# Expert phase: schedule of the short item's down projection on the tensor engine, and the release of the down-weight buffers

A Trainium2 kernel in raw Bass, reviewed for correctness before it was run.

## The reference

~~~python
import math
import jax, jax.numpy as jnp
from jax import lax
import numpy as np
D_MODEL = 1024
BATCH = 1
SEQ = 1024
DEPTH = 1
DEC_BATCH = 8
DEC_SEQ = 4
PAST_LEN = 8192
PAGE_SIZE = 128
D_A = D_MODEL // 2
H_A = 4
DK = D_A // H_A
DV = D_A // H_A
D_B = D_MODEL - D_A
POOL_WINDOWS = (2, 4, 8, 16)
POOL_GROUP = D_B // len(POOL_WINDOWS)
POOL_HIST = max(POOL_WINDOWS) - 1
D_MIX = D_A + D_B
D_IN = 4 * D_A + D_B
CHUNK = 64
N_EXPERTS = 32
TOP_K = 4
D_FF = 1024
SWIGLU_LIMIT = 7.0
SWIGLU_ALPHA = 1.702
EPS = 1e-6
kernel_name = "hymba_hgrn2_pool_moe_adaln_step"
def rmsnorm(x, w):
    xf = x.astype(jnp.float32)
    y = xf * lax.rsqrt(jnp.mean(xf * xf, axis=-1, keepdims=True) + EPS) * w.astype(jnp.float32)
    return y.astype(x.dtype)
def hgrn2_mix(q, f_pre, i, g, lb, head_norm, S0):
    f32 = jnp.float32
    Bn, T, _ = q.shape
    f = lb.astype(f32) + (1.0 - lb.astype(f32)) * jax.nn.sigmoid(f_pre.astype(f32))
    logf = jnp.log(f)
    k = 1.0 - f
    qa = jax.nn.silu(q.astype(f32))
    def heads(a):
        return a.reshape(Bn, T, H_A, -1).transpose(0, 2, 1, 3)
    qh, kh, gh, vh = heads(qa), heads(k), heads(logf), heads(i.astype(f32))
    C = min(CHUNK, T)
    n = -(-T // C)
    pad = n * C - T
    def chunks(a):
        a = jnp.pad(a, ((0, 0), (0, 0), (0, pad), (0, 0)))
        return a.reshape(Bn, H_A, n, C, a.shape[-1]).transpose(2, 0, 1, 3, 4)
    mask = jnp.tril(jnp.ones((C, C), dtype=bool))[:, :, None]
    def step(S, inp):
        qc, kc, vc, gc = inp
        b = jnp.cumsum(gc, axis=2)
        o_inter = jnp.einsum('bhtk,bhkv->bhtv', qc * jnp.exp(b), S)
        diff = b[:, :, :, None, :] - b[:, :, None, :, :]
        decay = jnp.exp(jnp.where(mask, diff, -jnp.inf))
        A = jnp.einsum('bhtk,bhsk,bhtsk->bhts', qc, kc, decay)
        o = o_inter + jnp.einsum('bhts,bhsv->bhtv', A, vc)
        b_last = b[:, :, -1:, :]
        S_new = jnp.exp(b_last[:, :, 0, :, None]) * S + jnp.einsum(
            'bhsk,bhsv->bhkv', kc * jnp.exp(b_last - b), vc)
        return S_new, o
    S, o = lax.scan(step, S0.astype(f32), (chunks(qh), chunks(kh), chunks(vh), chunks(gh)))
    o = o.transpose(1, 2, 0, 3, 4).reshape(Bn, H_A, n * C, DV)[:, :, :T]
    o = o * lax.rsqrt(jnp.mean(o * o, axis=-1, keepdims=True) + EPS) * head_norm.astype(f32)[None, :, None, :]
    o = o.transpose(0, 2, 1, 3).reshape(Bn, T, D_A) * jax.nn.silu(g.astype(f32))
    return o.astype(q.dtype), S
def pool_mix(v, hist, start, w_pool, pool_scale):
    f32 = jnp.float32
    T = v.shape[1]
    full = jnp.concatenate([hist.astype(v.dtype), v], axis=1)
    cs = jnp.pad(jnp.cumsum(full.astype(f32), axis=1), ((0, 0), (1, 0), (0, 0)))
    pos = start + jnp.arange(T) + 1
    outs = []
    for gi, w in enumerate(POOL_WINDOWS):
        ch = slice(gi * POOL_GROUP, (gi + 1) * POOL_GROUP)
        s = cs[:, POOL_HIST + 1:POOL_HIST + 1 + T, ch] - cs[:, POOL_HIST + 1 - w:POOL_HIST + 1 - w + T, ch]
        cnt = jnp.minimum(pos, w).astype(f32)[None, :, None]
        d = s / cnt - v[:, :, ch].astype(f32)
        outs.append(jnp.einsum('btc,cd->btd', d, w_pool[gi].astype(f32)))
    y = jnp.concatenate(outs, axis=-1) * pool_scale.astype(f32)
    return y.astype(v.dtype), full[:, -POOL_HIST:]
def moe(h, w_router, b_router, w_gu, b_gu, w_down, b_down):
    shp = h.shape
    hf = h.reshape(-1, shp[-1])
    n = hf.shape[0]
    logits = (hf @ w_router + b_router).astype(jnp.float32)
    top_val, top_idx = lax.top_k(logits, TOP_K)
    probs = jax.nn.softmax(top_val, axis=-1)
    flat_e = top_idx.reshape(-1)
    flat_tok = jnp.arange(n * TOP_K) // TOP_K
    order = jnp.argsort(flat_e)
    e_sorted = flat_e[order]
    tok_sorted = flat_tok[order]
    group_sizes = jnp.bincount(flat_e, length=N_EXPERTS).astype(jnp.int32)
    xs = hf[tok_sorted]
    gu = lax.ragged_dot(xs, w_gu, group_sizes) + b_gu[e_sorted]
    gate = jnp.minimum(gu[:, :D_FF], SWIGLU_LIMIT)
    up = jnp.clip(gu[:, D_FF:], -SWIGLU_LIMIT, SWIGLU_LIMIT)
    act = gate * jax.nn.sigmoid(SWIGLU_ALPHA * gate) * (up + 1.0)
    out = lax.ragged_dot(act.astype(w_down.dtype), w_down, group_sizes) + b_down[e_sorted]
    out = out * probs.reshape(-1)[order][:, None].astype(out.dtype)
    y = jax.ops.segment_sum(out, tok_sorted, num_segments=n)
    return y.reshape(shp).astype(h.dtype)
def layer(x, c, S0, hist, start, lb, w_ada, b_ada, norm1, norm2, w_in, hgrn_norm,
          w_pool, pool_scale, w_out, w_router, b_router, w_gu, b_gu, w_down, b_down):
    mod = (jax.nn.silu(c) @ w_ada + b_ada)[:, None, :]
    sh1, sc1, g1, sh2, sc2, g2 = jnp.split(mod, 6, axis=-1)
    h = rmsnorm(x, norm1) * (1 + sc1) + sh1
    u = h @ w_in
    q, f_pre, i, g, v = jnp.split(u, [D_A, 2 * D_A, 3 * D_A, 4 * D_A], axis=-1)
    o_a, S = hgrn2_mix(q, f_pre, i, g, lb, hgrn_norm, S0)
    o_b, new_hist = pool_mix(v, hist, start, w_pool, pool_scale)
    mix = jnp.concatenate([o_a, o_b], axis=-1) @ w_out
    x = x + g1 * mix
    h2 = rmsnorm(x, norm2) * (1 + sc2) + sh2
    x = x + g2 * moe(h2, w_router, b_router, w_gu, b_gu, w_down, b_down)
    return x, S, new_hist
def setup_inputs(seed: int = 0) -> dict:
    key = jax.random.key(seed)
    ks = jax.random.split(key, 24)
    f32 = jnp.float32
    nrm = lambda k, shp, s: jax.random.normal(k, shp, f32) * s
    return {
        "x_prompt": nrm(ks[0], (BATCH, SEQ, D_MODEL), 1.0),
        "x_sample": nrm(ks[1], (DEC_BATCH, DEC_SEQ, D_MODEL), 1.0),
        "state_hgrn": nrm(ks[2], (DEPTH, DEC_BATCH, H_A, DK, DV), 0.5),
        "state_pool": nrm(ks[3], (DEPTH, DEC_BATCH, POOL_HIST, D_B), 1.0),
        "c_prompt": nrm(ks[4], (BATCH, D_MODEL), 1.0),
        "c_sample": nrm(ks[5], (DEC_BATCH, D_MODEL), 1.0),
        "w_ada": nrm(ks[6], (DEPTH, D_MODEL, 6 * D_MODEL), 0.5 * D_MODEL ** -0.5),
        "b_ada": nrm(ks[7], (DEPTH, 6 * D_MODEL), 0.02),
        "norm1": 1.0 + nrm(ks[8], (DEPTH, D_MODEL), 0.02),
        "norm2": 1.0 + nrm(ks[9], (DEPTH, D_MODEL), 0.02),
        "w_in": nrm(ks[10], (DEPTH, D_MODEL, D_IN), D_MODEL ** -0.5),
        "lower_bounds": nrm(ks[11], (DEPTH + 1, D_A), 0.5),
        "hgrn_norm": 1.0 + nrm(ks[12], (DEPTH, H_A, DV), 0.02),
        "w_pool": nrm(ks[13], (DEPTH, len(POOL_WINDOWS), POOL_GROUP, POOL_GROUP), POOL_GROUP ** -0.5),
        "pool_scale": 1.0 + nrm(ks[14], (DEPTH, D_B), 0.1),
        "w_out": nrm(ks[15], (DEPTH, D_MIX, D_MODEL), D_MIX ** -0.5),
        "w_router": nrm(ks[16], (DEPTH, D_MODEL, N_EXPERTS), D_MODEL ** -0.5),
        "b_router": nrm(ks[17], (DEPTH, N_EXPERTS), 0.01),
        "w_gu": nrm(ks[18], (DEPTH, N_EXPERTS, D_MODEL, 2 * D_FF), D_MODEL ** -0.5),
        "b_gu": nrm(ks[19], (DEPTH, N_EXPERTS, 2 * D_FF), 0.02),
        "w_down": nrm(ks[20], (DEPTH, N_EXPERTS, D_FF, D_MODEL), D_FF ** -0.5),
        "b_down": nrm(ks[21], (DEPTH, N_EXPERTS, D_MODEL), 0.02),
        "final_norm": 1.0 + nrm(ks[22], (D_MODEL,), 0.02),
    }
def reference(x_prompt, x_sample, state_hgrn, state_pool, c_prompt, c_sample, w_ada, b_ada,
              norm1, norm2, w_in, lower_bounds, hgrn_norm, w_pool, pool_scale, w_out,
              w_router, b_router, w_gu, b_gu, w_down, b_down, final_norm):
    lbs = jnp.cumsum(jax.nn.softmax(lower_bounds.astype(jnp.float32), axis=0), axis=0)
    yp, ys = x_prompt, x_sample
    S0_prompt = jnp.zeros((x_prompt.shape[0], H_A, DK, DV), jnp.float32)
    hist_prompt = jnp.zeros((x_prompt.shape[0], POOL_HIST, D_B), x_prompt.dtype)
    Sp_l, Hp_l, Ss_l, Hs_l = [], [], [], []
    for l in range(DEPTH):
        params = (w_ada[l], b_ada[l], norm1[l], norm2[l], w_in[l], hgrn_norm[l], w_pool[l],
                  pool_scale[l], w_out[l], w_router[l], b_router[l], w_gu[l], b_gu[l],
                  w_down[l], b_down[l])
        yp, Sp, Hp = layer(yp, c_prompt, S0_prompt, hist_prompt, 0, lbs[l], *params)
        ys, Ss, Hs = layer(ys, c_sample, state_hgrn[l], state_pool[l], PAST_LEN, lbs[l], *params)
        Sp_l.append(Sp.astype(state_hgrn.dtype))
        Hp_l.append(Hp.astype(state_pool.dtype))
        Ss_l.append(Ss.astype(state_hgrn.dtype))
        Hs_l.append(Hs.astype(state_pool.dtype))
    y_prompt = rmsnorm(yp, final_norm)
    y_sample = rmsnorm(ys, final_norm)
    return (y_prompt, y_sample, jnp.stack(Sp_l), jnp.stack(Hp_l), jnp.stack(Ss_l), jnp.stack(Hs_l))
_drawn_inputs = setup_inputs
def setup_inputs(seed=0):
    import zlib
    import numpy as np
    out = dict(_drawn_inputs(seed))
    spreads = {}
    factors = {'norm1': 3.156,
     'norm2': 3.0,
     'hgrn_norm': 5.531,
     'b_router': 20.056,
     'b_gu': 8.0,
     'b_down': 42.403,
     'final_norm': 7.897}
    for name, (base, spread) in spreads.items():
        noise = np.random.default_rng([zlib.crc32(name.encode()), seed]).standard_normal(out[name].shape)
        drawn = base * np.exp(spread * noise) if base else spread * noise
        out[name] = __import__('jax').numpy.asarray(drawn.astype(out[name].dtype))
    for name, factor in factors.items():
        out[name] = (out[name] * factor).astype(out[name].dtype)
    return out
~~~

## The kernel before

This version passed the check below.

Parts that the change does not touch are left out, as marked.

~~~python
from contextlib import ExitStack
import concourse.bass as bass
from concourse import mybir
F32 = mybir.dt.float32
F32R = mybir.dt.float32r
BF16 = mybir.dt.bfloat16
I32 = mybir.dt.int32
U32 = mybir.dt.uint32
ALU = mybir.AluOpType
ACT = mybir.ActivationFunctionType
AX = mybir.AxisListType.X
P = 128
D = 1024
KT = D // P
H = 4
HW = H * P
D_IN = 4 * HW + HW
WINDOWS = (2, 4, 8, 16)
HIST = max(WINDOWS) - 1
NTOK = 1024
NB, TS = 8, 4
NS = NB * TS
TILES = NTOK // P
NT = NTOK + NS
NC = 1 + NB
MODS = 6
SH1, SC1, G1, SH2, SC2, G2 = range(MODS)
E = 32
TOPK = 4
FF = 1024
FT = FF // P
LIMIT = 7.0
ALPHA = 1.702
EPS = 1e-6
ITEM = P
TAILS = (32, 64)
TAIL = max(TAILS)
PARTS = 3
REGION = 12 * ITEM
SLOTS = E * REGION
GROUP, BLOCK = 6, 36
ITEMS = -(-(E + NT * TOPK // ITEM) // BLOCK) * BLOCK
ROWS = NT + P
IDLE = 1 + len(TAILS)
BLOCKS = (1, 2, 4, 8, 16, 32, 64)
BLOCKS_S = (1, 2)
CHUNKS = TILES // 2
USLOTS = 3
STEPS = 12
AHEAD_ADA = ((0, 7), (1, 3), (1, 7), (2, 3))
AHEAD_MOD = ((1, 1), (1, 5), (2, 1), (2, 5))
TILE_ADA = (0, 1, 4, 6)
TILE_MOD = (2, 3, 5, 6)
class Signals(dict):
# ... lines 55 to 57 left out
    def __missing__(self, name):
        self[name] = self.nc.alloc_semaphore(f"{self.phase}_{name}")
# ... lines 60 to 63 left out
def first_tile(t):
    return isinstance(t, int) and t == 0
def mixing(nc, a, scratch, out, keep):
    s = Signals(nc, "mix")
    with ExitStack() as ctx:
        def sb(name, shape, dt=F32):
            return ctx.enter_context(nc.sbuf_tensor(name, shape, dt))
# ... lines 71 to 95 left out
        RAMP = max(WINDOWS)
# ... lines 97 to 121 left out
        with ExitStack() as early:
            def at_first(name, shape, dt=F32):
                return early.enter_context(nc.sbuf_tensor(name, shape, dt))
# ... lines 125 to 127 left out
        with ExitStack() as ahead:
            def at_ahead(name, shape, dt=F32):
                return ahead.enter_context(nc.sbuf_tensor(name, shape, dt))
# ... lines 131 to 142 left out
        A = sb("A", [P, HW])
        S = sb("S", [P, HW])
# ... lines 145 to 157 left out
        PANELS = [2 * m + half for m in (SC1, SH1, G1, SC2, SH2, G2) for half in range(2)]
        EARLY, BEFORE = 4, 8
# ... lines 160 to 172 left out
        T0, T1, L0, L1, X0, X1, X2, X3 = (ctx.enter_context(nc.psum_tensor(n, [P, 512], F32))
# ... lines 174 to 199 left out
        NV = H * NB * (HIST + TS)
# ... lines 201 to 206 left out
        BLOCKS_FQ = 2 * H * CHUNKS
# ... lines 208 to 222 left out
        def _(sp):
            w_in_view = a["w_in"][0].rearrange("(k p) n -> p k n", p=P)
            ada_view = a["w_ada"][0].rearrange("(k p) n -> p k n", p=P)
            def panel(p):
                j, n = place_of(p), PANELS[p]
                if p >= EARLY:
                    sp.wait_ge(s["ada_mm"], max(p - 1, EARLY))
                    sp.wait_ge(s["modt"], max(p - 1, EARLY))
                sp.dma_start(wada[p], ada_view[:, :, n * 512:(n + 1) * 512]).then_inc(s[f"ada_in{j}"], 16)
                sp.dma_start(bada[j], a["b_ada"][0:1, n * 512:(n + 1) * 512].broadcast_to([NC, 512])).then_inc(s[f"ada_in{j}"], 16)
# ... lines 233 to 395 left out
        LV = len(BLOCKS) + 1
        PRE = 2
        @block.tensor
        def _(pe):
# ... lines 400 to 424 left out
            def block_fq(n):
# ... lines 426 to 432 left out
                for kt in range(KT):
                    if n in (0, H) and kt % 2 == 0:
                        pe.wait_ge(s["fq_hi"], panel * 4 + kt // 2 + 1)
                        pe.wait_ge(s["fq_lo"], panel * 4 + kt // 2 + 1)
# ... lines 437 to 498 left out
            def mix_sample(t, levels):
# ... lines 500 to 509 left out
                last.then_inc(s["o_mm"], 1)
            def states_sample(t, first, end):
                pe.wait_ge(s["kT"], t + 1)
                pe.wait_ge(s["Vz"], 1)
                for j in range(first, end):
                    bank = state_ps[j]
                    if j >= 3:
# ... lines 517 to 542 left out
            def project_out_sample(t):
                pe.wait_ge(s["oT"], t + 1)
                pe.wait_ge(s["pool_y"], t + 1)
                W = D // H
# ... lines 547 to 569 left out
            def tile(t, back):
                for j in range(LV):
                    if j == 1 and back == 2:
                        pe.wait_ge(s["lg"], t - 1)
                    level(t, P, j)
                    if back:
                        if j == 0 and back == 2:
                            pe.wait_ge(s["x1"], t - 1)
                        project_out(t - 1, j)
                    if first_tile(t) and j in TILE_ADA:
                        ada(BEFORE + TILE_ADA.index(j))
                transpose_k(t, P, T0)
# ... lines 582 to 625 left out
            for c in range(CHUNKS):
                for m in range(2 * H):
                    block_fq(c * 2 * H + m)
                    if m == 1 and c < CHUNKS - 1:
                        transpose_h(2 * c + 2, P)
                    if m == 4 and c < CHUNKS - 1:
                        transpose_h(2 * c + 3, P)
                    if m == 6 and c == CHUNKS - 2:
                        transpose_h(TILES, NS)
                    if (c, m) == AHEAD_ADA[0]:
# ... lines 636 to 736 left out
        def _(act):
# ... lines 738 to 756 left out
            def split_weights(panel, units=range(KT // 2)):
                raw = (w_v, w_i)[panel]
                act.wait_ge(s[("w_v_in", "w_i_in")[panel]], 16)
                act.wait_ge(s["ada_mm"], 2 * panel + 2)
                for u in units:
                    act.activation(fq[:, panel, 0, 2 * u:2 * u + 2, :], raw[:, 2 * u:2 * u + 2, :], ACT.Copy).then_inc(s["fq_hi"], 1)
            def high(n, T):
                high_part(n, T)
# ... lines 765 to 781 left out
            def gate_fq(n):
                N = width(n // (2 * H))
# ... lines 784 to 862 left out
            def tile(t, back):
                for i in range(PRE, LV - 1):
                    exps(t, P, i)
                    if back == 2 and i == 4:
                        soften(t - 2, P)
                    if first_tile(t) and i in TILE_MOD:
                        store_mod(BEFORE + TILE_MOD.index(i))
                k_rows(t, P, T0)
# ... lines 871 to 915 left out
            for n in range(BLOCKS_FQ):
                gate_fq(n)
                c, m = n // (2 * H), n % (2 * H)
                if c < CHUNKS - 1 and m in (1, 4):
                    t = 2 * c + (2 if m == 1 else 3)
                    high(t, P)
# ... lines 922 to 983 left out
        def _(dve):
# ... lines 985 to 1023 left out
            def split_weights(panel, units=range(KT // 2)):
                raw = (w_v, w_i)[panel]
                for u in units:
                    dve.wait_ge(s["fq_hi"], panel * 4 + u + 1)
                    cut = slice(2 * u, 2 * u + 2)
                    dve.tensor_tensor(fq[:, panel, 1, cut, :], raw[:, cut, :], fq[:, panel, 0, cut, :].bitcast(F32), ALU.subtract).then_inc(s["fq_lo"], 1)
            def low(n, T):
                dst, at = part_of(n, T)
# ... lines 1032 to 1070 left out
            def levels(t, between=()):
# ... lines 1072 to 1078 left out
                for i in range(PRE, LV - 1):
# ... lines 1080 to 1082 left out
                    for step in between.get(i, ()) if between else ():
                        step()
                    if first_tile(t) and i in TILE_ADA:
                        modulate(BEFORE + TILE_ADA.index(i))
                take(t, P, LV - 2)
# ... lines 1088 to 1125 left out
            def residual_sample():
                W = D // H
# ... lines 1128 to 1162 left out
            def choose(t, T):
                done = t * STEPS
                dve.wait_ge(s["lg"], t + 1)
                dve.sem_inc(s["met"], 1)
                dve.max(top[0:T, :], lg[0:T, :]).then_inc(s["rt"], 1)
                dve.wait_ge(s["rt"], done + 1)
                dve.tensor_scalar(sm[0:T, 0:1], top[0:T, 0:1], -1.0, None, ALU.mult).then_inc(s["nmax"], 1)
# ... lines 1170 to 1280 left out
            for n in range(BLOCKS_FQ):
                gate_fq(n)
                c, m = n // (2 * H), n % (2 * H)
                if c < CHUNKS - 1 and m in (1, 4):
                    t = 2 * c + (2 if m == 1 else 3)
                    low(t, P)
# ... lines 1287 to 1356 left out
            M = ITEMS + 2
# ... lines 1358 to 1364 left out
            for c in range(1, -(-(NT - TAIL) // ITEM)):
# ... lines 1366 to 1370 left out
                dve.wait_ge(s["im0"], step)
            dve.tensor_scalar(im["m"][:, 0:1], im["m"][:, 0:1], 1.0, None, ALU.max).then_inc(s["im0"], 1)
            step += 1
            dve.wait_ge(s["im0"], step)
# ... lines 1375 to 1407 left out
        def _(pool):
            def halves(ap, B):
                w = ap.rearrange("p (j two c) -> p j two c", two=2, c=B)
                return w[:, :, 0, :], w[:, :, 1, :]
            def levels(t, T, blocks, first=0):
                n = H * T
                for i, B in enumerate(blocks, first):
                    if T == P and i == 0:
                        pool.wait_ge(s["k"], t + 1)
                        pool.wait_ge(s["q_in"], t * 16 + 16)
# ... lines 1418 to 1583 left out
            for n in range(BLOCKS_FQ):
                store_fq(n)
                c, m = n // (2 * H), n % (2 * H)
                if c < CHUNKS - 1 and m in (1, 4):
                    store_hT(2 * c + (2 if m == 1 else 3), P)
                if (c, m) == (CHUNKS - 2, 6):
# ... lines 1590 to 1605 left out
            with pool.Fori(2, TILES - 1) as t:
                tile(t, 2)
            t, u, T = TILES - 1, TILES, NS
            keys(u, T)
            levels(t, P, BLOCKS[PRE:4], PRE)
            decay_k(u, T)
            levels(u, T, BLOCKS_S)
            pool.wait_ge(s["sam_mm"], 1)
            pool.memset(w_v[:, 0:2, :], 0.0).then_inc(s["c0"], 1)
            levels(t, P, BLOCKS[4:], 4)
            decay_q(t, P)
            decay_q(u, T)
            pool.wait_ge(s["c0"], done + 2)
            pool.wait_ge(s["qb"], u + 1)
            rows_q = sample["q"].rearrange("p (a c t) -> p a c t", a=2, c=2)
            for j in range(NB):
                last = pool.tensor_copy(Qz[:, :, :, j, j * TS:(j + 1) * TS], rows_q[:, :, :, j * TS:(j + 1) * TS])
            last.then_inc(s["Qz"], 1)
            windows(u, T, NB, vxs)
            gate_norm(u, T)
            list_slots(t - 2, P)
            pool.wait_ge(s["eb"], u + 1)
            pool.wait_ge(s["o_mm"], u + 1)
            for j in range(NB):
                last_of = sample["eb"].rearrange("p (m b t) -> p b m t", m=H, b=NB)[:, j, :, TS - 1:TS]
                pool.tensor_tensor(S0[:, j, :, :], S0[:, j, :, :], last_of.broadcast_to([P, H, P]), ALU.mult).then_inc(s["S_dec"], 1)
            pool.wait_ge(s["sam_mm"], 3)
            pool.wait_ge(s["v"], u + 1)
            for j in range(NB):
                last = pool.tensor_scalar(Vz[:, j, :], sample["v"][0:NS, :], seqmask[:, j:j + 1], 0.0, ALU.mult, ALU.add)
            last.then_inc(s["Vz"], 1)
            listed(t - 2)
            list_slots(t - 1, P)
            listed(t - 1)
            list_slots(t, P)
            list_slots(u, T)
            pool.wait_ge(s["listed"], 64 * (TILES + 1))
    s.clear()
def experts(nc, a, scratch, out, keep):
    s = Signals(nc, "moe")
    GU, GRAINS, RING = 2 * KT, 3 * KT, 8
    ORDER = [(kt, b) for kt in range(4) for b in range(2)] + [(kt, b) for b in range(2) for kt in range(4, KT)]
    TAILED = {6: (0, 1, 2), 11: (3, 4, 5, 6, 7)}
    FREED = [max(ORDER.index((kt, 1)), *(q for q, kts in TAILED.items() if kt in kts)) + 1 for kt in range(KT)]
    DN = KT // 2
    with ExitStack() as ctx:
        def sb(name, shape, dt=F32):
            return ctx.enter_context(nc.sbuf_tensor(name, shape, dt))
        def ps(name):
            return ctx.enter_context(nc.psum_tensor(name, [P, 512], F32))
        raw = [w[:, 2 * c:2 * c + 2, :] for w in (keep["w_out"], keep["spare"]) for c in range(KT // 2)] + [sb(f"raw{c}", [P, 2, 1024]) for c in range(KT, KT + DN)]
        hi = [sb(f"hi{j}", [P, 2, 512], F32R) for j in range(RING)]
        lo = [sb(f"lo{j}", [P, 2, 512], F32R) for j in range(RING)]
        table = sb("table", [1, (ITEMS + 2) * 3], I32)
        identm = keep["ident"]
        bgu = sb("bgu", [P, 2 * FF], BF16)
        eye = sb("eye", [P, E])
        sel = sb("sel", [P, P], BF16)
        idx, idx_u = keep["idx"], keep["idx_u"]
        spark = sb("spark", [1, 2])
        nxt = sb("nxt", [P, 3], I32)
        now = sb("now", [P, 3], I32)
        idx_t = sb("idx_t", [P, 3], I32)
        nxt_t = sb("nxt_t", [P, 3], I32)
        nxt_u = sb("nxt_u", [P, 3], I32)
        now_u = sb("now_u", [P, 3], I32)
        now_t = sb("now_t", [P, 3], I32)
        xg_t = sb("xg_t", [TAIL, D])
        xs_t = sb("xs_t", [P, KT * TAIL])
        xg = sb("xg", [P, D])
        xs = sb("xs", [P, KT, 2, P], F32R)
        sig, pair = sb("sigm", [P, 512]), sb("pair", [P, FF])
        gate, up = pair[:, 0:512], pair[:, 512:1024]
        act1 = sb("actm", [P, FF])
        aT = sb("aT", [P, FT, 2, P], F32R)
        y = act1
        act_t = act1[:, 512:1024]
        pg = [[ps(f"pg{u}{b}") for b in range(2)] for u in range(2)]
        py = [ps("py0"), ps("py1")]
        pt = [ps("pt0"), ps("pt1")]
        block = ctx.enter_context(nc.Block())
        gu_view = a["w_gu"][0].rearrange("e (k p) n -> e k p n", p=P)
        dn_view = a["w_down"][0].rearrange("e (k p) n -> e p k n", p=P)
        ALL = TILES + 1
        tiles = [(t, NS if t == TILES else P) for t in range(ALL)]
        pdense = keep["pdense"]
        late = [raw[c][:, half, :] for c in range(RING // 2, KT + DN) for half in range(2)]
        early = [raw[c][:, half, :] for c in range(RING // 2) for half in range(2)]
        x1 = late[0:ALL]
        gate2, fnorm, gate2_s, bdown = late[ALL], late[ALL + 1], late[ALL + 2], late[ALL + 3]
        bdown_g = early[7]
        acc = late[ALL + 4:] + early
        FIRST = len(late) - ALL - 4
        STACK = 3 * E
# ... lines 1700 to 1729 left out
                    body(i, 0)
                with eng.Else():
                    with eng.If(cls < 2):
                        body(i, TAILS[0])
                    with eng.Else():
                        body(i, TAILS[1])
            rounds(eng, choose)
        def chunk(q):
            return ORDER[q][0] if q < GU else KT + (q - GU) // 2
        def part(T, u):
            return slice(None) if T == TAILS[0] else u
        def per_group(T):
            return T * FF // P
        def aT_t(T):
            return xs_t[:, 0:KT * T].rearrange("p (c t) -> p c t", t=P)
        def grain(q):
            if q < GU:
                return raw[chunk(q)][:, :, ORDER[q][1] * 512:(ORDER[q][1] + 1) * 512]
            return raw[chunk(q)][:, q % 2, :].rearrange("p (u n) -> p u n", u=2)
        def wait_used(eng, i, q):
            if q < GRAINS - 1:
                eng.wait_ge(s["used"], i * (GRAINS - 1) + q + 1)
            else:
                eng.wait_ge(s["y_mm1"], i + 1)
        @block.sync
        def _(sp):
            sp.dma_start(table[:, :], scratch["table"].rearrange("i c -> (i c)").unsqueeze(0)).then_inc(s["table"], 16)
            sp.dma_start(bgu[0:PARTS * E, :], scratch["bias"]).then_inc(s["b_in"], 16)
            for c in range(KT):
                sp.sem_inc(s[f"raw{c}"], 16)
            def load(e, c):
                if c < KT:
                    dst, src = raw[c][:, :, :].rearrange("p u n -> p (u n)"), gu_view[bass.ds(e, 1), c].rearrange("o p n -> (o p) n")
                else:
                    dst, src = raw[c][:, :, :], dn_view[bass.ds(e, 1), :, 2 * (c - KT):2 * (c - KT) + 2, :].rearrange("o p k n -> (o p) k n")
                sp.dma_start(dst, src).then_inc(s[f"raw{c}"], 16)
            sp.wait_ge(s["xg"], 16)
            sp.wait_ge(s["xg_t"], 16)
            for c in range(KT, KT + DN):
                load(0, c)
            sp.wait_ge(s["table"], 16)
            def wait_freed(i, c):
                if c < KT:
                    wait_used(sp, i, FREED[c] - 1)
                else:
                    wait_used(sp, i, GU + 2 * (c - KT) + 1)
            def reload(i, e_next, c):
                wait_freed(i, c)
                load(e_next, c)
            def item(i):
                e_next = field(sp, i + 1, 1, E - 1)
                for c in range(RING // 2):
                    reload(i, e_next, c)
                with sp.If(field(sp, i + 1, 0, IDLE) < IDLE):
                    for c in range(RING // 2, KT + DN):
                        reload(i, e_next, c)
                with sp.Else():
                    for k in range(ALL + 4):
                        if k % 2 == 0:
                            wait_freed(i, RING // 2 + k // 2)
                        rows_of(k)
            def rows_of(k):
                if k < ALL:
                    t, T = tiles[k]
                    sp.dma_start(x1[t][0:T, :], scratch["x1"][t * P:t * P + T, :]).then_inc(s[f"x1{t}"], 16)
                elif k == ALL:
                    sp.dma_start(gate2, scratch["mod"][0:1, G2 * D:].broadcast_to([P, D])).then_inc(s["rows"], 16)
                elif k == ALL + 1:
                    sp.dma_start(fnorm, a["final_norm"].unsqueeze(0).broadcast_to([P, D])).then_inc(s["rows"], 16)
                elif k == ALL + 2:
                    for j in range(NB):
                        sp.dma_start(gate2_s[j * TS:(j + 1) * TS, :], scratch["mod"][1 + j:2 + j, G2 * D:].broadcast_to([TS, D])).then_inc(s["rows_s"], 16)
                elif k == ALL + 3:
                    for g in range(3):
                        sp.dma_start(bdown[g * E:(g + 1) * E, :], a["b_down"][0]).then_inc(s["bdown"], 16)
            each_item(sp, item)
            sp.wait_ge(s["last"], 32)
            for t, T in tiles:
                if t == FIRST:
                    sp.wait_ge(s["act_end"], 1)
                    sp.wait_ge(s["dve_end"], 1)
                sp.dma_start(acc[t][0:T, :], scratch["acc"][t * P:t * P + T, :]).then_inc(s[f"acc{t}"], 16)
            for t, T in tiles:
                sp.wait_ge(s["res"], t + 1)
                dst = out["y_s"].rearrange("b t d -> (b t) d") if t == TILES else out["y_p"][0, t * P:(t + 1) * P, :]
                sp.dma_start(dst, res[t % 3][0:T, :]).then_inc(s[f"out{t % 3}"], 16)
            for j in range(3):
                sp.wait_ge(s[f"out{j}"], 16 * (ALL // 3))
        @block.gpsimd
        def _(pool):
            def load_slots(item):
                first = field(pool, item, 2, SLOTS - ITEM - TAIL)
                pool.dma_start(idx[:, :], scratch["slots"][bass.ds(first, P), :]).then_inc(s["idx"], 16)
                for T, rows in zip(TAILS, (idx_t, idx_u)):
                    for g in range(P // T):
                        pool.dma_start(rows[g * T:(g + 1) * T, :], scratch["slots"][bass.ds(first + P, T), :]).then_inc(s["idx"], 16)
            def gather(item):
                pool.wait_ge(s["idx"], item * 112)
# ... lines 1828 to 1889 left out
        def _(pe):
# ... lines 1891 to 1895 left out
                for c in range(4):
                    last = pe.transpose(bank[:, c * P:(c + 1) * P], xg[:, (half * 4 + c) * P:(half * 4 + c + 1) * P], identm[:, :])
                last.then_inc(s["x_ps"], 1)
            def transpose_act(i, b):
                pe.wait_ge(s["act"], i * 2 + b + 1)
                for c in range(4):
                    last = pe.transpose(pt[0][:, c * P:(c + 1) * P], act1[:, (b * 4 + c) * P:(b * 4 + c + 1) * P], identm[:, :])
                last.then_inc(s["aT_ps"], 1)
            def down_hi(kt, n):
                q = GU + kt
                pe.matmul(py[n][:, :], aT[:, kt, 0, :], hi[q % RING][:, n, :], start=(kt == 0), stop=False)
                pe.matmul(py[n][:, :], aT[:, kt, 0, :], lo[q % RING][:, n, :], start=False, stop=False)
            def down_lo(kt, n):
                return pe.matmul(py[n][:, :], aT[:, kt, 1, :], hi[(GU + kt) % RING][:, n, :], start=False, stop=(kt == KT - 1))
            def tail_rows(i, T):
                pe.wait_ge(s["xg_t"], i * 16 + 16)
                pe.sem_inc(s["met"], 1)
                for kt in range(KT):
                    last = pe.transpose(pt[0][:, kt * T:(kt + 1) * T], xg_t[0:T, kt * P:(kt + 1) * P], identm[0:T, 0:T])
                last.then_inc(s["xt_ps"], 1)
            def tail_bias(T):
                W = per_group(T)
                for u in range(W // 256):
                    for g in range(P // T):
                        pe.matmul(py[u][g * T:(g + 1) * T, :], sel[:, 0:T],
                                  bgu[:, :].rearrange("e (u n) -> e u n", u=2)[:, part(T, u), g * W:(g + 1) * W], start=True, stop=False)
            def tail_up(kt, T):
                W = per_group(T)
                for u in range(W // 256):
                    for g in range(P // T):
                        last = pe.matmul(py[u][g * T:(g + 1) * T, :], xs_t[:, kt * T:(kt + 1) * T], raw[kt][:, part(T, u), g * W:(g + 1) * W],
                                         start=False, stop=(kt == KT - 1))
                return last
            def tail_act(i, T):
                pe.wait_ge(s["act_t"], i + 1)
                for c in range(per_group(T) // P):
                    last = pe.transpose(pg[0][0][:, c * P:(c + 1) * P], act_t[:, c * P:(c + 1) * P], identm[:, :])
                last.then_inc(s["aTt_ps"], 1)
            def tail_down(kt, T):
                W = per_group(T)
                g, c = kt // (W // P), kt % (W // P)
                for n in range(P // T):
                    last = pe.matmul(pg[1][0][n * T:(n + 1) * T, 0:W], aT_t(T)[:, c, g * T:(g + 1) * T],
                                     raw[KT + kt // 2][:, kt % 2, n * W:(n + 1) * W], start=(kt == 0), stop=(kt == KT - 1))
                return last
            def down_tail(i, first, T):
                for c in range(2):
                    pe.wait_ge(s[f"raw{KT + first // 2 + c}"], i * 16 + 16)
                for k in range(4):
                    last = tail_down(first + k, T)
                return last
            HEAD, FOOT = 4, 4
            def bias(i, b):
                if b == 0:
                    pe.wait_ge(s["sel"], i + 1)
                    pe.wait_ge(s["xlo"], i * 2 + 2)
                    pe.wait_ge(s["y_t"], i + 1)
                pe.wait_ge(s["up"], i * 2 + 1 + b)
                for u in range(2):
                    pe.matmul(pg[u][b][:, :], sel[:, :], bgu[:, u * FF + b * 512:u * FF + (b + 1) * 512], start=True, stop=False)
            def up_grain(i, q):
                kt, b = ORDER[q]
                pe.wait_ge(s["lo"], i * GRAINS + q + 1)
                wh, wl = hi[q % RING], lo[q % RING]
                for u in range(2):
                    pe.matmul(pg[u][b][:, :], xs[:, kt, 0, :], wh[:, u, :], start=False, stop=False)
                    pe.matmul(pg[u][b][:, :], xs[:, kt, 0, :], wl[:, u, :], start=False, stop=False)
                for u in range(2):
                    last = pe.matmul(pg[u][b][:, :], xs[:, kt, 1, :], wh[:, u, :], start=False, stop=(kt == KT - 1))
                last.then_inc(s["used"], 1)
            def down_grain(i, kt):
                pe.wait_ge(s["lo"], i * GRAINS + GU + kt + 1)
                for n in range(2):
                    down_hi(kt, n)
                if kt % 4 == 0:
                    pe.wait_ge(s["alo"], i * 2 + kt // 4 + 1)
                for n in range(2):
                    last = down_lo(kt, n)
                last.then_inc(s["used"], 1)
            def head(i):
                for q in range(HEAD):
                    if q < 2:
                        bias(i, q)
                    up_grain(i, q)
            def item(i, tail):
                if tail:
                    tail_rows(i, tail)
                else:
                    for name in ("xt_ps", "gt_mm", "aTt_ps", "yt_mm"):
                        pe.sem_inc(s[name], 1)
                for q in range(HEAD, GU):
                    if tail and q in TAILED:
                        pe.wait_ge(s["lo"], i * GRAINS + q + 1)
                    if tail and q == min(TAILED):
                        pe.wait_ge(s["xt"], i + 1)
                        pe.wait_ge(s["y0"], i + 1)
                        pe.wait_ge(s["y1"], i + 1)
                        pe.sem_inc(s["met"], 1)
                        tail_bias(tail)
                    if tail:
                        for k in TAILED.get(q, ()):
                            last = tail_up(k, tail)
                        if q == GU - 5:
                            last.then_inc(s["gt_mm"], 1)
                    up_grain(i, q)
                transpose_act(i, 0)
                if tail:
                    tail_act(i, tail)
                transpose_rows(i + 1, 0)
                pe.wait_ge(s["aT"], i * 2 + 1)
                pe.wait_ge(s["y0"], i + 1)
                pe.wait_ge(s["y1"], i + 1)
                for kt in range(FOOT):
                    if kt == 2:
                        transpose_act(i, 1)
                    if kt == 3:
                        transpose_rows(i + 1, 1)
                    if tail and kt == 0:
                        pe.wait_ge(s["aT_t"], i + 1)
                        down_tail(i, 0, tail)
                    down_grain(i, kt)
                pe.wait_ge(s["aT"], i * 2 + 2)
                if tail:
                    down_tail(i, FOOT, tail).then_inc(s["yt_mm"], 1)
            def foot(i):
                for kt in range(FOOT, KT - 2):
                    down_grain(i, kt)
                pe.wait_ge(s["lo"], i * GRAINS + GRAINS)
                for n in range(2):
                    for kt in (KT - 2, KT - 1):
                        down_hi(kt, n)
                        last = down_lo(kt, n)
                        if n and kt == KT - 2:
                            last.then_inc(s["used"], 1)
                    last.then_inc(s[f"y_mm{n}"], 1)
            def run_in(count):
                for k in range(count):
                    pe.matmul(pg[k % 2][1][:, 0:P], identm[:, :], identm[:, :], start=True, stop=True)
            run_in(15)
            for half in range(2):
                transpose_rows(0, half, pt[1 - half])
            run_in(10)
            pe.wait_ge(s["b_in"], 16)
            pe.wait_ge(s["table"], 16)
            per_class(pe, item, head, foot)
            for t, T in tiles:
                for g in range(1 if t == TILES else 3):
                    last = pe.matmul(ppT[t // 4][g * E:(g + 1) * E, t % 4 * P:t % 4 * P + T], pdense[0:T, t, :], identm[0:T, 0:T], start=True, stop=True)
                if t % 4 == 3 or t == TILES:
                    last.then_inc(s["pT_ps"], 1)
            def residual_rows(t, T):
                pe.wait_ge(s[f"x1{t}"], 16)
                if t == 0:
                    pe.wait_ge(s["act_end"], 1)
                if t == 1:
                    pe.wait_ge(s["pT"], 3)
                    pe.wait_ge(s["pT_lo"], 2)
                if t == 3:
                    pe.wait_ge(s["dve_end"], 1)
                if t >= 4:
                    pe.wait_ge(s["sum"], t - 3)
                for c in range(2):
                    pe.matmul(z[t % 4][c][0:T, :], identm[0:T, 0:T], x1[t][0:T, c * 512:(c + 1) * 512], start=True, stop=False)
            def bias_rows(t, T):
                if t == 0:
                    pe.wait_ge(s["bd_hi"], 1)
                    pe.wait_ge(s["bd_lo"], 1)
                if t % 4 == 0 and t < TILES:
                    pe.wait_ge(s["pT_lo"], t // 4 + 1)
                for c in range(2):
# ... lines 2066 to 2079 left out
        def _(act):
            def split_hi(i, q):
                act.wait_ge(s[f"raw{chunk(q % GRAINS)}"], (i + q // GRAINS) * 16 + 16)
                if q >= RING:
                    wait_used(act, i, q - RING)
# ... lines 2085 to 2094 left out
            def item(i, tail):
                act.activation(spark[:, 1:2], spark[:, 0:1], ACT.Sigmoid)
                if tail:
                    act.wait_ge(s["xt_ps"], i + 1)
                    act.activation(xs_t[:, 0:KT * tail], pt[0][:, 0:KT * tail], ACT.Copy).then_inc(s["xt"], 1)
                for q in range(RING, GU + 3):
                    split_hi(i, q)
                if not tail:
                    for name in ("xt", "sig_t", "aT_t", "y_t"):
                        act.sem_inc(s[name], 1)
                if tail:
                    act.wait_ge(s["gate_t"], i + 1)
                    act.activation(sig[:, 0:per_group(tail)], gate[:, 0:per_group(tail)], ACT.Sigmoid, scale=ALPHA).then_inc(s["sig_t"], 1)
                squash(i, 0)
                for q in range(GU + 3, GU + 5):
                    split_hi(i, q)
                act_cols(i, 0)
                if tail:
                    act.wait_ge(s["aTt_ps"], i + 1)
                    act.activation(aT_t(tail), pg[0][0][:, 0:per_group(tail)].rearrange("p (c t) -> p c t", t=P), ACT.Copy).then_inc(s["aT_t"], 1)
                squash(i, 1)
                rows_hi(i + 1, 0)
                split_hi(i, GU + 5)
                split_hi(i, GU + 6)
                act_cols(i, 1)
                rows_hi(i + 1, 1)
                split_hi(i, GU + 7)
                if tail:
                    act.wait_ge(s["yt_mm"], i + 1)
                    T, W = tail, per_group(tail)
                    for n in range(P // T):
# ... lines 2126 to 2162 left out
        def _(dve):
# ... lines 2164 to 2170 left out
            def swiglu(i, b):
                wait_used(dve, i, (GU - 4 if b == 0 else GU) - 1)
                if b:
                    dve.wait_ge(s["act"], i * 2 + 1)
# ... lines 2175 to 2177 left out
                dve.tensor_scalar(gate[:, :], pg[0][b][:, :], LIMIT, None, ALU.min).then_inc(s["gate"], 1)
                dve.tensor_scalar(up[:, :], pg[1][b][:, :], -LIMIT, LIMIT, ALU.max, ALU.min).then_inc(s["up"], 1)
                dve.wait_ge(s["sig"], i * 2 + b + 1)
                dve.wait_ge(s["now"], i + 1)
# ... lines 2182 to 2189 left out
            def swiglu_tail(i, T):
                W = per_group(T)
# ... lines 2192 to 2196 left out
                dve.tensor_scalar(gate[:, 0:W], gate_ps, LIMIT, None, ALU.min).then_inc(s["gate_t"], 1)
                dve.tensor_scalar(up[:, 0:W], up_ps, -LIMIT, LIMIT, ALU.max, ALU.min).then_inc(s["up_t"], 1)
                dve.wait_ge(s["sig_t"], i + 1)
                dve.wait_ge(s["now"], i + 1)
# ... lines 2201 to 2214 left out
            def head(i):
                for q in range(RING, GU + 3):
                    split_lo(i, q)
            def item(i, tail):
# ... lines 2219 to 2223 left out
            def foot(i):
                swiglu(i, 0)
                for q in range(GU + 3, GU + 5):
                    split_lo(i, q)
                act_lo(i, 0)
                swiglu(i, 1)
                rows_lo(i + 1, 0)
                split_lo(i, GU + 5)
                split_lo(i, GU + 6)
                act_lo(i, 1)
                rows_lo(i + 1, 1)
                select(i + 1)
                split_lo(i, GU + 7)
                for q in range(RING):
                    split_lo(i, GRAINS + q)
# ... lines 2239 to 2308 left out
def build(nc, a, out):
    def dram(name, shape, dt=F32):
        return nc.dram_tensor(name, shape, dt, kind="Internal").ap()
# ... lines 2312 to 2324 left out
    with ExitStack() as ctx:
        keep = {
            "pdense": ctx.enter_context(nc.sbuf_tensor("pdense", [P, TILES + 1, E], F32)),
            "ident": ctx.enter_context(nc.sbuf_tensor("ident", [P, P], F32)),
            "idx": ctx.enter_context(nc.sbuf_tensor("idx", [P, 3], I32)),
            "idx_u": ctx.enter_context(nc.sbuf_tensor("idx_u", [P, 3], I32)),
        }
        with nc.sbuf_tensor("ada_w", [P, 4, KT, HW], F32) as ada_w:
            keep["ada_w"] = ada_w
        with nc.sbuf_tensor("fq", [P, 2, 2, KT, HW], F32R) as fq:
            keep["fq"] = fq
        for name in ("w_out", "spare"):
            keep[name] = ctx.enter_context(nc.sbuf_tensor(name, [P, KT, D], F32))
        mixing(nc, a, scratch, out, keep)
        experts(nc, a, scratch, out, keep)
OUTPUTS = {
# ... lines 2341 to 2343 left out
def kernel(**inputs):
# ... lines 2345 to 2349 left out
    for name, value in inputs.items():
        arrays["in_" + name] = np.ascontiguousarray(value)
        a[name] = nc.dram_tensor("in_" + name, arrays["in_" + name].shape, F32, kind="ExternalInput").ap()
    out = {name: nc.dram_tensor("out_" + name, shape, F32, kind="ExternalOutput").ap() for name, shape in OUTPUTS.items()}
# ... lines 2354 to 2357 left out
~~~

## The change

The down projection of an item's short tail used to run in two halves, one before the first down grain and one after the fourth. The change runs all eight of its K steps in one stretch after the fourth grain, so that the main path's down grains start without waiting for `aT_t`, the copy of the tail's transposed activation. `FOOT` moves up to the scope of `experts`, and `wait_freed` uses it, so that a down-weight buffer is reloaded only once the tail has read it too.

~~~diff
--- before.py
+++ after.py
@@ -1647,8 +1647,9 @@
     ORDER = [(kt, b) for kt in range(4) for b in range(2)] + [(kt, b) for b in range(2) for kt in range(4, KT)]
     TAILED = {6: (0, 1, 2), 11: (3, 4, 5, 6, 7)}
     FREED = [max(ORDER.index((kt, 1)), *(q for q, kts in TAILED.items() if kt in kts)) + 1 for kt in range(KT)]
     DN = KT // 2
+    FOOT = 4
     with ExitStack() as ctx:
         def sb(name, shape, dt=F32):
             return ctx.enter_context(nc.sbuf_tensor(name, shape, dt))
         def ps(name):
@@ -1771,9 +1772,9 @@
             def wait_freed(i, c):
                 if c < KT:
                     wait_used(sp, i, FREED[c] - 1)
                 else:
-                    wait_used(sp, i, GU + 2 * (c - KT) + 1)
+                    wait_used(sp, i, GU + max(FOOT, 2 * (c - KT) + 1))
             def reload(i, e_next, c):
                 wait_freed(i, c)
                 load(e_next, c)
             def item(i):
@@ -1937,15 +1938,15 @@
                 for n in range(P // T):
                     last = pe.matmul(pg[1][0][n * T:(n + 1) * T, 0:W], aT_t(T)[:, c, g * T:(g + 1) * T],
                                      raw[KT + kt // 2][:, kt % 2, n * W:(n + 1) * W], start=(kt == 0), stop=(kt == KT - 1))
                 return last
-            def down_tail(i, first, T):
-                for c in range(2):
-                    pe.wait_ge(s[f"raw{KT + first // 2 + c}"], i * 16 + 16)
-                for k in range(4):
-                    last = tail_down(first + k, T)
+            def down_tail(i, T):
+                for c in range(DN):
+                    pe.wait_ge(s[f"raw{KT + c}"], i * 16 + 16)
+                for k in range(KT):
+                    last = tail_down(k, T)
                 return last
-            HEAD, FOOT = 4, 4
+            HEAD = 4
             def bias(i, b):
                 if b == 0:
                     pe.wait_ge(s["sel"], i + 1)
                     pe.wait_ge(s["xlo"], i * 2 + 2)
@@ -2009,15 +2010,13 @@
                     if kt == 2:
                         transpose_act(i, 1)
                     if kt == 3:
                         transpose_rows(i + 1, 1)
-                    if tail and kt == 0:
-                        pe.wait_ge(s["aT_t"], i + 1)
-                        down_tail(i, 0, tail)
                     down_grain(i, kt)
                 pe.wait_ge(s["aT"], i * 2 + 2)
                 if tail:
-                    down_tail(i, FOOT, tail).then_inc(s["yt_mm"], 1)
+                    pe.wait_ge(s["aT_t"], i + 1)
+                    down_tail(i, tail).then_inc(s["yt_mm"], 1)
             def foot(i):
                 for kt in range(FOOT, KT - 2):
                     down_grain(i, kt)
                 pe.wait_ge(s["lo"], i * GRAINS + GRAINS)
~~~

## The check

The check is the build for the chip, then a run in the instruction-level simulator with its race detector on. The run must end, and the outputs must be finite and agree with the reference within bounds. The ways it can end:

A. it passes
B. a data race: two accesses to the same memory (SBUF, PSUM or DRAM) that nothing orders, a PSUM bank conflict among them
C. a semaphore race: a wait that different increments can meet, or an increment or clear that is not ordered with a wait and can change what the wait sees
D. deadlock or hang: instructions wait on each other for ever, whether the build finds the cycle, the simulator stops, or the run times out
E. NaN or inf turns up in an output or on the way
F. wrong values: finite, but they differ from the reference by more than the check allows
G. a read of memory that was never written or still holds another tile's data, or an access out of bounds
H. the build refuses the kernel: no space, an operand or instruction that the hardware rules do not allow, or a check of the builder such as low-precision accumulation
I. the chip stops the program with an error

## The review, before the run

**Reload of the down weights (`raw[KT]` to `raw[KT+3]`), the riskiest part.** The sync queue writes them. The split code on the scalar and vector engines reads them, and so does `tail_down` on the tensor engine.
- The tail's reads of K steps 0 to 3 now come after down grain 3, so the old thresholds (`GU + 1`, `GU + 3`) would let chunks 8 and 9 be overwritten too early.
- The new line is `wait_used(sp, i, GU + max(FOOT, 2 * (c - KT) + 1))`. It gives grains 20, 20, 21 and 23 for chunks 8 to 11.
- Grain 20 is `down_grain(i, 4)`, the first of `foot(i)`, which the tensor engine issues after `down_tail(i, tail)`. `used` rises on a matmul there, and matmuls finish in program order. So `used >= i*23 + 21` covers every tail read of chunks 8 and 9.
- Chunk 10 waits for grain 21. Chunk 11 waits for grain 23, which `wait_used` turns into `y_mm1`. Both are later still.
- The split reads are covered because each down grain waits for `lo`.

**Count of `used`.** There are 16 up grains, 4 down grains in `item`, 2 in `foot`, and one from K step 6: 23 = `GRAINS - 1`. The change adds and drops no increment, and grain 20 is the 21st.

**Deadlock through the later reload.**
- The sync queue now stops at chunk 8 until grain 20. By then it has issued chunks 0 to 7 for the next item.
- Grain 20 needs `lo` for grain 20, which comes from this item's `raw[10]`, loaded an item earlier.
- The splits that run ahead into the next item (`GRAINS + q`, q < 8) touch chunks 0 to 3 only. There is no cycle.
- In the idle branch, `rows_of` waits on chunks 4 to 10. The last item still has a `foot`, so those waits are met.

**The moved `aT_t` wait.** The scalar engine copies `aT_t` before `squash(i, 1)`, and that leads to `act >= 2i+2`, which `transpose_act(i, 1)` already awaits at `kt == 2`. The wait is therefore met by then and cannot block. A later item's increment cannot meet it: the non-tail `sem_inc` follows splits that need `used` of item i+1, and a tail increment needs the next `aTt_ps`.

**`raw` waits.** All four are taken at `i * 16 + 16`. The next DMA on each semaphore is issued only after a later grain of this item, so the counts stay exact.

**PSUM.**
- `pg[1][0]` takes the tail's output. The vector engine finished reading it before `act >= 2i+1`, awaited in `transpose_act(i, 0)`. The next `bias` waits for `y_t`, after the scalar engine has evacuated it.
- `start=(kt == 0)` opens groups on separate quadrants: two groups of 64 partitions with W = 512, or four of 32 with W = 256. The PSUM page of the Trainium skill confines a start to the bank and the written quadrants, so no group clears another.
- The sum runs kt 0 to 7 as before, so the numbers are unchanged.
- `py` is rewritten by down grain 0, after the tail's gate and up were read: `tail_act` still waits for `act_t` first.
- `pt[0]` is rewritten by `transpose_act(i, 1)` after the `alo` wait at kt 0. Nothing there relied on the removed `aT_t` wait.

**`xs_t`.** It holds the transposed tail activation until the last `tail_down`. The next write follows `xt_ps` of a later item, which comes later in tensor-engine order.

**Scope and build.** `FOOT` is read as a closure, and the local assignment is gone. Of the two calls to `down_tail` one is gone, and the other changed with its signature. No shape, dtype or allocation changes. The longest run of waits before one instruction stays at about six.

**Least trusted place.** The release threshold of chunks 8 and 9 deserves the least trust. It is right only if `foot(i)` follows `item(i, tail)` in every class. The body of `per_class` is not shown, but the old release of chunks 10 and 11 already depended on that order.

Chances: A 0.94, B 0.02, C 0.01, D 0.01, E 0.002, F 0.006, G 0.004, H 0.006, I 0.002.

Forecast: A

## The result

The version passed the check. It also gave the right result on a Trainium2 chip.

## Which parts matter

Each of these was run through the same check:

- the change without its part at lines 1775 to 1775 (from `wait_used(sp, i, GU + 2 * (c - KT) + 1)`) of the kernel before: failed with a data race ("RaceCondition: Single-core race (core 0) / READ(raw8) without proper synchronization with prior op WRITE(raw8) that updates moe_raw8 to 48, but this READ only waited on moe_raw8 >= 32 since its last clear or decrement (12 increments before that are not counted). The prior op is SDMA packets on HWDGE queue of SP (qSPDynamicHW) engines 0,1,2,3,4,5,6,7,8,9,10,11,12,13,14,15 (#213 on engine 0). / Prior Instruction I-5371 :  SP DMACopy out=[dt.float32@raw8_set:[[2048, 128], [1024, 2], [1, 1024]], R64[SP_bcreg0_lo:SP_bcreg0_hi]] in=[dt.float32@in_w_down_set:R[")

## Why

The change delays the tail's reads of the first down-weight chunks, so the buffers must be held longer. The line that holds them is the one the runs decide on.

**Release of `raw[8]` and `raw[9]`.** The new line is `wait_used(sp, i, GU + max(FOOT, 2 * (c - KT) + 1))`, with `GU` 16, `KT` 8 and `FOOT` 4. For chunks 8, 9, 10 and 11 it names grains 20, 20, 21 and 23.
- Grain 20 means `used >= i*23 + 21`. That increment sits on the last matmul of `down_grain(i, 4)`, the first grain of `foot(i)`.
- On the tensor queue it comes after `down_tail(i, tail)`. The TensorE page of the Trainium skill says matmuls start and finish in program order, so the increment implies that every tail read has ended.
- The wait also covers the splits of chunks 8 and 9. They feed grains 16 to 19, and each down grain waits for `lo`.

**What the run without this part shows.** With the old line, chunk 8 is released at grain 17, that is at `used >= i*23 + 18`. That is the second of the four down grains, and the tail now reads the chunk only after the fourth.
- The check reported a data race on `raw8`: the write takes `moe_raw8` to 48, while the read had waited only for 32.
- The tail waits for `i * 16 + 16`, which is 32 at i = 1 in the index the waits use. The next load of that buffer brings 48.
- The message as printed does not name the reading instruction. `tail_down` is the reader whose position moved, and the split reads stay covered by `lo`.

**Small slips nearby (not run).** A `FOOT` of 3 in the `max`, with the loop left at four grains, would release chunks 8 and 9 at grain 19. That increment comes from `down_grain(i, 3)`, ahead of the tail. Chunks 10 and 11 are safe with the old numbers, since 21 and 23 already lie in `foot(i)`.

**Counts.** `used` still rises 23 times per item: 16 up grains, four down grains in `item`, two in `foot`, and one at `kt == KT - 2`. The change touches none of these increments.

**No cycle from the later release.** The sync queue stops at chunk 8 until grain 20, having issued chunks 0 to 7 (in the idle branch, chunks 0 to 3 and the rows that go into 4 to 7). Grain 20 needs the split of `raw[10]`, which the item before loaded, or for item 0 the loads ahead of the loop. Splits that run ahead (`GRAINS + q` with q below 8) need chunks 0 to 3 only.

**The moved `aT_t` wait.** On the scalar queue the copy to `aT_t(tail)` comes before `squash(i, 1)`. The tensor queue has awaited `act` at `i * 2 + 2` in `transpose_act(i, 1)` before it reaches the new wait, so the wait cannot close a cycle.

**PSUM and values.** `pg[1][0]` is written later but inside the same free stretch: after `act` for half 0, and before the next `bias`, which waits for `y_t`. The K steps still run 0 to 7 with `start=(kt == 0)` on the first. The order of each sum is unchanged.

**Not settled.** Only the release line was tested alone. The moved `aT_t` wait and the merged `raw` waits were not run separately. The body of `per_class` is left out, so the order of `item` before `foot` is inferred from the pass and from the old thresholds. No timing is shown, so whether the schedule gains speed is open.

## On a chip

The version also gave the right result on a Trainium2 chip, so little is left open for this input. The release of the weight buffers rests on matmuls completing in issue order, which the Trainium skill's TensorE page states; that other inputs, with other mixes of tail classes, also run right on a chip rests on nothing shown.

## The review in hindsight

The review forecast A, and that was right. The deciding step was the count for the release: the new line "gives grains 20, 20, 21 and 23 for chunks 8 to 11", and grain 20 comes after `down_tail(i, tail)` on the tensor queue.

It also said that "the old thresholds (`GU + 1`, `GU + 3`) would let chunks 8 and 9 be overwritten too early". The run without the new line confirms this for `raw8`; the message as printed does not mention `raw9`. The place it trusted least is the part that the run found necessary.

It marked the order of `item` and `foot` as resting on a body that is not shown, which was fair. No real flaw stands out.

## What to carry to other kernels

When a change moves a read later in one engine's order, recount the release that lets the next load overwrite that buffer. The semaphore value must imply that the last moved read has completed: check that its increment sits on that read, on a later engine instruction that cannot finish before it, or behind a wait or an explicit drain that covers it. A threshold that was right for the old order can become a data race, as the run without the new release line shows. Work the threshold out per buffer, since here only two of the four needed a later one.
